# A change to a kernel

A Trainium2 kernel in Tile. Each change is traced through the code before it is run; then its result is given, and at the end why.

## The inputs

From the reference program:

~~~python
D_MODEL = 1024
BATCH = 1
SEQ = 256
DEPTH = 2
BRANCH_WIDTH = 512
N_BRANCHES = 3
SWA_Q_HEADS = 8
SWA_KV_HEADS = 2
SWA_GROUP = SWA_Q_HEADS // SWA_KV_HEADS
SWA_HEAD_DIM = BRANCH_WIDTH // SWA_Q_HEADS
WINDOW = 128
N_BUCKETS = 32
MAX_DISTANCE = 128
CONV_CHANNELS = BRANCH_WIDTH
CONV_WIDTH = 31
MLA_HEADS = 8
MLA_Q_RANK = 256
MLA_KV_RANK = 128
MLA_NOPE_DIM = 64
MLA_ROPE_DIM = 32
MLA_V_DIM = BRANCH_WIDTH // MLA_HEADS
ROPE_THETA = 10000.0
Q_BLOCK = 128
D_FF = 4 * D_MODEL
EPS = 1e-6
NEG_INF = -1e30
IN_SPLIT_SIZES = (
    SWA_Q_HEADS * SWA_HEAD_DIM,
    SWA_KV_HEADS * SWA_HEAD_DIM,
    SWA_KV_HEADS * SWA_HEAD_DIM,
    2 * CONV_CHANNELS,
    MLA_Q_RANK,
    MLA_KV_RANK,
    MLA_ROPE_DIM,
    N_BRANCHES * D_MODEL,
)
IN_COLS = sum(IN_SPLIT_SIZES)
IN_SPLIT_POINTS = tuple(sum(IN_SPLIT_SIZES[: i + 1]) for i in range(len(IN_SPLIT_SIZES) - 1))
DEPTH_2 = 1
GRID_W = 64
CTX_LEN = 256
H_RET = 4
RET_DK = 128
RET_DV = 128
RET_W = H_RET * RET_DV
def setup_inputs(seed=0):
    out = dict(first_inputs(seed))
    for name, value in second_inputs(seed + 1).items():
        if name != "x":
            out[name + "_2"] = value
    return out
def setup_inputs(seed=0):
    import zlib
    import numpy as np
    out = dict(_drawn_inputs(seed))
    spreads = {}
    factors = {'swa_sinks': 5.902,
     'g_q_norm': 4.025,
     'g_kv_norm': 3.303,
     'b_conv_ln': 3.579,
     'norm_mix_post_2': 4.203,
     'norm_ffn_post_2': 6.246,
     'gdn_a_log_2': 2.812,
     'ret_gn_w_2': 4.008,
     'gdn_norm_w_2': 4.677}
    for name, (base, spread) in spreads.items():
        noise = np.random.default_rng([zlib.crc32(name.encode()), seed]).standard_normal(out[name].shape)
        drawn = base * np.exp(spread * noise) if base else spread * noise
        out[name] = jnp.asarray(drawn.astype(out[name].dtype))
    for name, factor in factors.items():
        out[name] = (out[name] * factor).astype(out[name].dtype)
    return out
~~~

## The kernel

This version passes the check below. Parts that the changes do not touch are left out, as marked.

~~~python
import math
from collections import deque
from contextlib import ExitStack
import numpy as np
import concourse.bass as bass
import concourse.tile as tile
from concourse import mybir
F32 = mybir.dt.float32
F32R = mybir.dt.float32r
BF16 = mybir.dt.bfloat16
I32 = mybir.dt.int32
AF = mybir.ActivationFunctionType
# ... lines 13 to 15 left out
P = 128
D = 1024
S = 256
KD = D // P
# ... lines 20 to 24 left out
def _t5_thresholds():
    t = list(range(16))
# ... lines 27 to 29 left out
    for j in range(16, 32):
        t.append(int(n[np.argmax(large >= j)]))
    return t
NE = 64
# ... lines 34 to 39 left out
SHD = 2
TIERS = ((0, 128), (12, 64), (40, 32))
ORDER = (0, 2, 0, 0, 1, 1, 0, 1, 1, 0, 1, 2, 0, 1, 1, 2)
CST = {"cst3": ["iota", "r63", "glt", "lt3", "c63"], "cst": ["ident", "cols"], "cstm": ["mca", "mca2", "mband", "dup"],
       "cst2": ["le", "ge", "lt", "gt", "id32"] + [f"{a}{1 << i}" for i in range(5) for a in "lu"]
       + ["ropec", "ropes", "ip1", "rip", "dfw", "dbw", "cols2"]}
def _consts():
    c = {}
    i = np.arange(P)
    c["ident"] = np.eye(P)
# ... lines 50 to 60 left out
        same = r // (2 * s) == j // (2 * s)
# ... lines 62 to 83 left out
    cols = np.zeros((P, 8))
    cols[:, 0] = np.array([t5[j] for j in range(32)] * 4)
    cols[:, 1] = i
    cols[:, 2] = i % 64
    r = i % 64
    f = np.exp(np.float32(-math.log(10000.0)) * np.arange(16, dtype=np.float32) / np.float32(16)).astype(np.float32)
    cols[:, 3] = f[r % 16]
    cols[:, 4] = np.where(r < 32, 0.25, 0.0)
    cols[:, 5] = np.where(r < 32, PI / 2, 0.0)
    cols[:, 6] = np.where(r < 32, 1.0, np.where(r < 48, -1.0, 1.0))
    cols[:, 7] = i % 32
    c["cols"] = cols
    dup = np.zeros((P, P))
    for kk in range(64):
        dup[kk, 64 + kk % 32] = 1.0
        dup[kk, 96 + kk % 32] = 1.0
# ... lines 100 to 102 left out
        at = 0
# ... lines 104 to 114 left out
def _layout(inp):
# ... lines 116 to 128 left out
    at = 0
    for l in range(DEPTH):
        for n in VEC_L:
# ... lines 132 to 134 left out
            vec.append(m)
# ... lines 136 to 138 left out
        vec.append(m)
# ... lines 140 to 142 left out
        vec.append(m)
    voff["g_final"] = at
    vec.append(_cols(a["g_final"]))
# ... lines 146 to 166 left out
    vec, at = [], 0
    for n, m in (("c", _cols(a["c_2"][0])), ("c_ctx", _cols(a["c_ctx_2"])), ("b_mod", _cols(a["b_mod_2"][0])),
# ... lines 169 to 178 left out
        vec.append(m)
# ... lines 180 to 193 left out
    o["w_gu"] = np.ascontiguousarray(gu.transpose(0, 2, 1, 3)).reshape(NE, P, KD * 512)
    dn = a["w_down_2"][0].reshape(NE, 2, P, 2, 512)
    o["w_ed"] = np.ascontiguousarray(dn.transpose(0, 2, 3, 1, 4)).reshape(NE, P, 2048)
    return o, off, voff
class Kern:
    def __init__(self, tc, A, coff, voff, out, dbg=None):
        self.tc, self.nc, self.A, self.coff, self.voff, self.out = tc, tc.nc, A, coff, voff, out
        self.dbg = dbg
        self.mp = self.wlo = None
        self.es = ExitStack()
        self.pre = deque()
        self.scr = tc.nc.dram_tensor("scratch", (NE, P, 2), F32).ap()
    def dump(self, name, ap):
        if self.dbg is not None and name in self.dbg:
            self.nc.sync.dma_start(self.dbg[name], ap)
    @staticmethod
    def drain(*gens):
        for g in gens:
            for _ in g:
                pass
    @staticmethod
    def lockstep(*gens):
        gens = list(gens)
        while gens:
            for g in list(gens):
# ... lines 219 to 226 left out
    def merge(*streams):
        live = [[g, 0, n] for g, n in streams]
        while live:
# ... lines 230 to 234 left out
    def mm(self, out, l, r, start, stop):
        return self.nc.tensor.matmul(out, l, r, start=start, stop=stop)
    def mm3(self, out, L, R, n, start=True, stop=True):
        for k in range(n):
            for i, (l, r) in enumerate(((0, 0), (0, 1), (1, 0))):
                self.mm(out, L[l](k), R[r](k), start and i == 0 and k == 0, stop and i == 2 and k == n - 1)
    def act(self, out, in_, f, **kw):
        self.nc.scalar.activation(out, in_, f, **kw)
    def tt(self, out, a, b, op, eng=None):
        (eng or self.nc.vector).tensor_tensor(out, a, b, op)
    def ts(self, out, a, s1, op0, s2=None, op1=None, eng=None):
        e = eng or self.nc.vector
        if op1 is None:
            return e.tensor_scalar(out, a, s1, None, op0)
        return e.tensor_scalar(out, a, s1, s2, op0, op1)
    def stt(self, out, a, s, b, op0, op1):
        self.nc.vector.scalar_tensor_tensor(out, a, s, b, op0, op1)
    def split(self, hi, lo, src, lo_eng=None):
        self.act(hi, src, AF.Copy)
        self.tt(lo, src, hi.bitcast(F32), ALU.subtract, lo_eng)
# ... lines 255 to 260 left out
    def wload(self, src, n, pre=True):
        if pre and self.pre:
            return self.pre.popleft()
# ... lines 264 to 266 left out
        self.split(hi[:, :n], lo[:, :n], raw[:, :n], self.wlo)
        return hi[:, :n], lo[:, :n]
    def pd(self):
        return self.psd.tile([P, 512], F32, name="pd", tag="pd", bufs=3)
    def pm(self):
        return self.psm.tile([P, 512], F32, name="pm", tag="pm", bufs=4)
# ... lines 273 to 277 left out
    def c(self, name):
        part, o, n = self.coff[name]
        return self.cst[part][:, o:o + n]
    def setup(self, ctx, part, wctx):
# ... lines 282 to 296 left out
        for i in range(0, KD * S, 512):
            nc.sync.dma_start(x[:, i:i + 512], A["xT"][:, i:i + 512])
            if i < 1024 and part != "moe":
                self.pre.append(self.wload(A["w_q0"][i // 512], WCH, False))
        nc.scalar.dma_start(self.cst["cst"], A["cst"])
        self.ident = self.c("ident")
# ... lines 303 to 316 left out
    def rope_tables(self, ap):
        nc, cp, pq = self.nc, self.cp1, self.pq
        cols = self.c("cols")
        fr, ph, pi2, sg = cols[:, 3:4], cols[:, 4:5], cols[:, 5:6], cols[:, 6:7]
# ... lines 321 to 344 left out
    def t5_bias(self, tp):
# ... lines 346 to 348 left out
        first = tp.tile([P, 1], F32, name="first")
        th = self.c("cols")[:, 0:1]
        self.ts(first, th, 0.0, ALU.not_equal)
        dl = tp.tile([P, 8], F32, name="dl")
        self.ts(dl, rb[:, 1], first, ALU.mult)
# ... lines 354 to 366 left out
        for b in range(2):
            nk = 32 if b == 0 else 64
            ng = 4 * nk
            for h0 in range(0, nk, 16):
                n = tp.tile([P, 16, P], I32, name="n", bufs=2)
                self.tt(n, self.pq[:, None, b * P:(b + 1) * P].to_broadcast([P, 16, P]),
                        pk[:, b * 32 + h0:b * 32 + h0 + 16][:, :, None].to_broadcast([P, 16, P]),
                        ALU.subtract, nc.gpsimd)
                oh = tp.tile([P, 16, P], BF16, name="oh", bufs=2)
# ... lines 376 to 385 left out
    def rsqrt(self, src, n, scale, eps, sm=None):
# ... lines 387 to 392 left out
        for _ in range(3):
# ... lines 394 to 397 left out
    def rows(self, cols, dst):
        ps = self.pm()
        for t in range(2):
            self.mm(ps[:, t * P:(t + 1) * P], cols[:, t:t + 1].to_broadcast([P, P]), self.ident, True, True)
        self.act(dst, ps[:, :S], AF.Copy)
        return dst
    def rstd(self, sqs, n, name, dst=None):
        ps = self.pst_()
        for t in range(2):
            for k, sq in enumerate(sqs):
# ... lines 408 to 410 left out
    def rstd_rows(self, sqs, n, tmp):
        ps = self.pm()[:, 0:S]
        for k, sq in enumerate(sqs):
# ... lines 414 to 426 left out
    def dense_g(self, src, kt, nt, X, cb, m=P, kparts=1, per=1, pair=2):
        full = not isinstance(X, (tuple, list))
        ps = None
        for f in range(nt):
            if f % pair == 0:
                ps = self.pd()
# ... lines 433 to 456 left out
    def attend(self, mp, b, h0, score, evac, sink, vtok, vcol, Y):
# ... lines 458 to 466 left out
        st = mp.tile([P, 4, 4], F32, name="st", tag="st", bufs=2)
        nc.vector.tensor_reduce(st[:, 0], sc[:, :, :nk], AX.X, ALU.max)
        if sink is not None:
            sk = sink[:, h0:h0 + 4]
            self.tt(st[:, 0], st[:, 0], sk, ALU.max)
        self.ts(st[:, 1], st[:, 0], -1.0, ALU.mult)
        for h in range(4):
            self.act(sc[:, h, :nk], sc[:, h, :nk], AF.Exp, bias=st[:, 1, h:h + 1], accum_out=st[:, 2, h:h + 1])
        if sink is not None:
            self.tt(st[:, 0], sk, st[:, 0], ALU.subtract)
            self.act(st[:, 0], st[:, 0], AF.Exp)
            self.tt(st[:, 2], st[:, 2], st[:, 0], ALU.add)
        nc.vector.reciprocal(st[:, 3], st[:, 2])
        yield
        for h in range(4):
            self.act(sc[:, h, :nk], sc[:, h, :nk], AF.Copy, scale=st[:, 3, h:h + 1])
        pT = mp.tile([P, 2, 4, P], F32, name="pT", tag="pT", bufs=2)
        for kt in range(b + 1):
            ps = self.pm()
            for h in range(4):
                nc.tensor.transpose(ps[:, h * P:(h + 1) * P], sc[:, h, kt * P:(kt + 1) * P], self.ident)
            self.act(pT[:, kt], ps.rearrange("p (h q) -> p h q", h=4), AF.Copy)
            yield
        ps = self.pm()
# ... lines 491 to 498 left out
        self.split(Y[0][:, j:j + 2, b * P:(b + 1) * P], Y[1][:, j:j + 2, b * P:(b + 1) * P], o)
    def mix(self, l, XG, r):
        tp = lambda n: self.tc.tile_pool(name=f"{n}{l}", bufs=1, reuse_waits="tile")
        with tp("q") as qp:
            Q = self.queries(l, XG, r, qp)
# ... lines 504 to 520 left out
    def ff(self, l, XM, r, fp, res):
        for hf in range(2):
            H = self.hilo("H", 16, fp)
            def cb_up(f, ps, nf):
# ... lines 525 to 527 left out
                self.split(H[0][:, f:f + 2], H[1][:, f:f + 2], t)
            yield from self.dense_g(lambda i: self.A[f"w_up{l}"][hf * 16 + i], KD, 16, XM, cb_up)
            last = l == DEPTH - 1
            if hf:
                res["X"] = None if last else self.hilo("X", KD)
                res["acc"] = [self.acc_() for _ in range(2 if last else 1)]
            def cb_dn(f, ps, nf):
                t = self.ap.tile([P, 2, S], F32, name="bt", tag="bt", bufs=2)
                self.tt(t, self.two(ps), r[:, None, :].to_broadcast([P, 2, S]), ALU.mult)
# ... lines 537 to 548 left out
    def queries(self, l, XG, r, qp):
        nc, A, two = self.nc, self.A, self.two
        rb = r[:, None, :].to_broadcast([P, 2, S])
        qT = qp.tile([P, 4, S], F32, name="qT")
        kk = qp.tile([P, 2, S], F32, name="kk")
        vT = qp.tile([P, S], F32, name="vT")
        def cb_q(f, ps, nf):
# ... lines 556 to 558 left out
            for g in range(2):
                for hf in range(2):
                    self.tt(kk[hf * 64:(hf + 1) * 64, g, :], ps[g * 64:(g + 1) * 64, 0:S], r[g * 64:(g + 1) * 64], ALU.mult)
# ... lines 562 to 564 left out
        ps = self.pm()
        for t in range(2):
            nc.tensor.transpose(ps[:, t * P:(t + 1) * P], vT[:, t * P:(t + 1) * P], self.ident)
        self.act(vtok.rearrange("p a b -> p (a b)"), ps[:, :2 * P], AF.Copy)
        return r, rb, qT, kk, vtok
    def mixer(self, l, XG, Q, mp):
        nc, ap, A = self.nc, self.ap, self.A
        two = self.two
        r, rb, qT, kk, vtok = Q
# ... lines 574 to 590 left out
        def score_a(b, h, o):
            hp = (h % 2) * 64
            self.mm(o, qT[hp:hp + 64, h // 2, b * P:(b + 1) * P], kk[hp:hp + 64, h // 4, 0:P * (b + 1)], True, True)
# ... lines 594 to 606 left out
        def latents():
# ... lines 608 to 611 left out
            rq.append(self.rstd([sq[:, 0], sq[:, 1]], 256, f"rq{l}")[1])
# ... lines 613 to 616 left out
            self.split(C[0], C[1], cq)
# ... lines 618 to 626 left out
        def gates(n, gs, f):
            g = mp.tile([P, 2, S], F32, name="gb", tag="gb", bufs=NGB)
            gs.append(g)
            return gate(n, f, 2, g)
        def branch(n, Y, f, gate):
            def cb(_, ps, nf):
# ... lines 633 to 638 left out
                if n == 2:
                    self.split(M[0][:, f:f + 2], M[1][:, f:f + 2], m[:, f:f + 2])
# ... lines 641 to 645 left out
        def cb_uq(f, ps, nf):
            self.tt(qc[:, f:f + 2], two(ps), rq[0][:, None, :].to_broadcast([P, 2, S]), ALU.mult)
        def score_c(b, h, o):
            self.mm(o, qc[:, h, b * P:(b + 1) * P], kc[:, h, 0:P * (b + 1)], True, True)
        def evac_c(b, h, ps, dst):
            m = self.c("mca2" if b else "mca")
            self.tt(dst, ps, m[:, None, :].to_broadcast([P, 2, P * (b + 1)]), ALU.add)
        def latent():
# ... lines 654 to 658 left out
            self.act(kc[64:128], ps[64:128, None, 0:S].to_broadcast([64, 8, S]), AF.Copy)
            wk = self.wload(A[f"w_uk{l}"][0], 1024)
            for h0 in range(0, 8, 2):
                ps = self.pd()
# ... lines 663 to 668 left out
            vc.append(mp.tile([P, 4, S], F32, name="vc", tag="vc").rearrange("p (a b) t -> p a (b t)", a=2))
            for t in range(2):
                ps = self.pd()
# ... lines 672 to 685 left out
        ps = self.pm()
# ... lines 687 to 699 left out
        for j in range(4):
# ... lines 701 to 704 left out
            self.split(yb[0][:, j], yb[1][:, j], cv[:, j])
# ... lines 706 to 731 left out
    def modulation(self, js, mp):
        nc = self.nc
        for j in js:
            for hf in range(2):
                acc = [mp.tile([P, 512], F32, name=f"acc{a}", tag=f"acc{a}") for a in range(2 if j < 2 else 1)]
                for k in range(KD):
# ... lines 738 to 740 left out
                    for a, x in reversed(list(enumerate(acc))):
# ... lines 742 to 748 left out
                for a, x in enumerate(acc):
# ... lines 750 to 757 left out
        if 0 in js:
# ... lines 759 to 798 left out
    def tr4(self, dst, srcs, scale=None):
        ps = self.pm()
        for i, x in enumerate(srcs):
            self.nc.tensor.transpose(ps[:, i * P:(i + 1) * P], x, self.ident)
# ... lines 803 to 809 left out
    def rope2(self, dst, ps, f, scale, pool):
        C, Sn = (self.c(n)[:, None, :].to_broadcast([P, 2, S]) for n in ("ropec", "ropes"))
# ... lines 812 to 832 left out
        ps = self.pst_()
# ... lines 834 to 841 left out
    def state_features(self, X, base, pool, rope, F):
# ... lines 843 to 869 left out
        F["be"] = base.tile([P, 2, 8], F32, name="be")
        def cb_ab(f, ps, nf):
# ... lines 872 to 874 left out
            for t in range(2):
                self.nc.tensor.transpose(pt[:, t * 16:(t + 1) * 16], ab[:, t * P:(t + 1) * P], self.ident[0:16, 0:16])
# ... lines 877 to 880 left out
    def gdn_gates(self, p3, la, be, pool):
# ... lines 882 to 886 left out
        self.tt(x, p3[:, :, 0:8], self.v("2dtb", None, 0, 8)[:, None, :].to_broadcast([P, 2, 8]), ALU.add)
# ... lines 888 to 901 left out
        self.stt(la, e, -1.0, al[:, None, :].to_broadcast([P, 2, 8]), ALU.mult, ALU.mult)
    def b4(self, x):
        return x[:, :, None].to_broadcast([P, 4, P])
# ... lines 905 to 917 left out
    def gdn_prep(self, F, d, n, pool, kk, qk, G):
        nc = self.nc
        la, be = F["la"][:, n, d * 4:d * 4 + 4], F["be"][:, n, d * 4:d * 4 + 4]
        tri = self.c("ge" if d else "le")
        gp = self.pm()
        for h in range(4):
            self.mm(gp[:, h * P:(h + 1) * P], la[:, h:h + 1].to_broadcast([P, P]), tri, True, True)
# ... lines 925 to 934 left out
        G["egl"], G["tail"], G["neb"], G["be"], G["eg"] = gc[:, 2], gc[:, 3], gc[:, 4], be, gc[:, 5]
# ... lines 936 to 942 left out
        self.tt(T, E, kk, ALU.mult)
# ... lines 944 to 951 left out
        m4 = lambda name, p=slice(0, P): self.c(name)[p, None, :].to_broadcast([p.stop - p.start, 4, 32])
        b32 = [slice(i, i + 32) for i in range(0, P, 32)]
        X, Y, C = (pool.tile([P, 4, 32], F32, name=n, tag=n, bufs=2) for n in ("iX", "iY", "iC"))
# ... lines 955 to 964 left out
        for s in (2, 4, 8, 16):
# ... lines 966 to 971 left out
            yp = self.pm()
            for h in range(4):
                for a in b32:
                    self.mm(yp[a, h * 32:(h + 1) * 32], C[a, h], Y[a, h], True, True)
            self.tt(Y, Y, q4(yp[:, 0:P]), ALU.subtract)
# ... lines 977 to 980 left out
        B = slice(64 * d, 64 * d + 64)
# ... lines 982 to 1000 left out
        A = slice(64 - B.start, 128 - B.start)
# ... lines 1002 to 1013 left out
    def gdn_step(self, F, G, n, s_old, s_new, pool, o):
# ... lines 1015 to 1029 left out
        if s_new is not None:
            sp = self.pm()
            vt = pool.tile([P, 4, P], F32, name="vt", tag="gr", bufs=2)
            self.tt(vt, vn, self.b4(G["tail"]), ALU.mult, self.nc.gpsimd)
# ... lines 1034 to 1055 left out
    def context(self, c2):
        nc, A = self.nc, self.A
        tp = lambda n: self.tc.tile_pool(name=n, bufs=1, reuse_waits="tile")
        with tp("cb") as base:
            with tp("c1") as pool:
                X = self.hilo("Xc", KD, pool)
                cT = [pool.tile([P, 4, S], F32, name="cT", tag="fT", bufs=2) for _ in range(2)]
                for i, x in enumerate(cT):
# ... lines 1064 to 1070 left out
                for _ in range(PAD):
# ... lines 1072 to 1091 left out
    def gdn_preps(self, F, pool, out, G):
        def chunk(n):
            K = F["gkT"][:, :, n * P:(n + 1) * P]
            M = [(None, None)] * 2
            for i, m in enumerate((("gt", "lt"), ("le", "ge"))[:1 + out]):
# ... lines 1097 to 1103 left out
                for d in range(2):
                    self.tt(M[i][d], ks, self.c(m[d])[:, None, :].to_broadcast([P, 4, P]), ALU.mult, self.nc.gpsimd)
# ... lines 1106 to 1110 left out
    def dump_states(self):
        for i, a in enumerate("rg"):
            for d, b in enumerate("fb"):
                self.dump(f"init_{a}{b}", self.S[i][d].rearrange("p h e -> p (h e)"))
    def head_norm(self, o, mean, pool):
        st = pool.tile([P, 8], F32, name="hn", tag="hn", bufs=2)
        o8 = o.rearrange("p t h e -> p (t h) e")
        b = lambda x: x[:, :, None].to_broadcast([P, 8, P])
        if mean:
            self.nc.vector.tensor_reduce(st, o8, AX.X, ALU.add)
            self.ts(st, st, -1.0 / P, ALU.mult)
            self.tt(o8, o8, b(st), ALU.add)
# ... lines 1123 to 1134 left out
        ps = self.pst_()
# ... lines 1136 to 1151 left out
    def mixer2(self, r1, r12, rffn):
        nc, A, two, x = self.nc, self.A, self.two, self.xT
        tp = lambda n: self.tc.tile_pool(name=n, bufs=1, reuse_waits="tile")
        with tp("mb") as base:
# ... lines 1156 to 1161 left out
            X = self.hilo("X", KD)
            with tp("m1") as pool:
# ... lines 1164 to 1188 left out
                for n in range(2):
                    sl = slice(n * P, (n + 1) * P)
# ... lines 1191 to 1196 left out
                    for d in range(2):
                        q = pool.tile([P, 4, P], F32, name="rqd", tag="rqd", bufs=2)
                        self.tt(q, F["rqT"][:, :, sl], self.rQ[d], ALU.mult, nc.gpsimd)
                        qd.append(q)
# ... lines 1201 to 1208 left out
            with tp("m2") as pool:
                G = {}
                new = [pool.tile([P, 4, P], F32, name=f"sg{d}", tag=t, bufs=1) for d, t in enumerate(("kkmgt", "kkmlt"))]
# ... lines 1212 to 1230 left out
    def logits_x(self):
# ... lines 1232 to 1235 left out
        ps = self.pm()
        for k in range(KD):
            self.mm(ps[:, 128:192], self.f_b[:, k:k + 1].to_broadcast([P, P]), wr[:, k], k == 0, k == KD - 1)
# ... lines 1239 to 1246 left out
    def mix_out(self, X, ro, go, rg, gz, gates, pool, rffn, wr, lx):
        nc, A, two, x = self.nc, self.A, self.two, self.xT
        gates.append(pool.tile([P, 8, S], F32, name="gates1"))
# ... lines 1250 to 1252 left out
        for o, w, g, nm in ((ro, "2gn_w", rg, "yr"), (go, "2gdn_w", gz, "yg")):
            y = self.hilo(nm, 4, pool)
            for h in range(4):
                ps = self.pm()
                for t in range(2):
                    nc.tensor.transpose(ps[:, t * P:(t + 1) * P], o[:, t, h], self.ident)
                t = pool.tile([P, S], F32, name="yt", tag="yt", bufs=2)
                self.stt(t, ps[:, 0:S], self.v(w, None, h), g[:, h], ALU.mult, ALU.mult)
                self.split(y[0][:, h], y[1][:, h], t)
            Y.append(y)
# ... lines 1263 to 1265 left out
        for b in range(2):
            def cbm(f, ps, nf, b=b):
# ... lines 1268 to 1274 left out
                self.split(M[0][:, f:f + 2], M[1][:, f:f + 2], mm_[:, f:f + 2])
# ... lines 1276 to 1283 left out
        def cbo(f, ps, nf):
# ... lines 1285 to 1301 left out
            else:
                last.extend(t)
        self.dense(lambda i: A["w_o2"][i], KD, KD, M, cbo, pair=1)
        acc = [self.pst_()] + [self.pm()] * 2
        for i in range(3):
            for t in range(2):
                c = slice(t * P, (t + 1) * P)
# ... lines 1309 to 1332 left out
        with self.tc.issue_after(sc.ins):
            for k in range(0, KD, 2):
                o = og[:, k:k + 2]
                e = nc.gpsimd if k >= KPOOL else nc.vector
                self.tt(o, o, r1[:, None, :].to_broadcast([P, 2, S]), ALU.mult, e)
                self.tt(x[:, k:k + 2], x[:, k:k + 2], o, ALU.add, e)
        self.dump("xm", x.rearrange("p k t -> p (k t)"))
    def moe(self, r):
        tc = self.tc
        with ExitStack() as es:
            pool = lambda n: tc.tile_pool(name=n, bufs=1, reuse_waits="tile")
            self.rp = es.enter_context(tc.tile_pool(name="ring", bufs=1, side="right", reuse_waits="tile"))
# ... lines 1345 to 1348 left out
            X = self.y().bitcast(F32).rearrange("p i (k s) -> p (i k) s", k=4)
            with pool("moea") as a:
# ... lines 1351 to 1353 left out
                with tc.issue_after(self.ranked):
                    down = self.shared(X, a)
            with pool("moeb") as b:
                self.mb = b
                self.experts(down)
# ... lines 1359 to 1361 left out
        t = self.rp.tile([P, WCH], F32, name="ring", tag="ring", bufs=NRING)
        self.nc.sync.dma_start(t[:, :src.shape[-1]], src)
        return t[:, :src.shape[-1]]
    def ffn_input(self, r, X):
        x = self.xT
        for k in range(0, KD, 2):
            self.tt(X[:, k:k + 2], x[:, k:k + 2], r[:, None, :].to_broadcast([P, 2, S]), ALU.mult, self.nc.gpsimd if k >= KPOOL else None)
# ... lines 1369 to 1371 left out
            for t in range(2):
                for j in range(2):
                    c = (t * 2 + j) * P
                    self.nc.tensor.transpose(ps[:, c:c + P], X[:, k + j, t * P:(t + 1) * P], self.ident)
            hi, lo = (self.tok[:, i, :, k * P:(k + 2) * P] for i in range(2))
            self.split(hi, lo, ps.rearrange("p (t f) -> p t f", t=2))
    def route(self, rt):
        nc, mp = self.nc, self.mp
        s = self.sc
        b = rt.tile([P, 2, NE], F32, name="biased")
        self.tt(b, s, self.v("2rbias", None, 0, NE)[:, None, :].to_broadcast([P, 2, NE]), ALU.add)
# ... lines 1383 to 1393 left out
        for t in range(2):
            o = gs[:, t, None, :].to_broadcast([P, 8, 8])
            m = gs[:, t, :, None].to_broadcast([P, 8, 8])
            self.tt(c1[:, t], o, m, ALU.is_gt)
            self.tt(c2[:, t], o, m, ALU.is_equal)
# ... lines 1399 to 1405 left out
        for t in range(2):
            g8 = lambda x: x[:, t].rearrange("p (g e) -> p g e", g=8)
            bc = lambda x: x[:, t, :, None].to_broadcast([P, 8, 8])
# ... lines 1409 to 1421 left out
        ps = self.pm()
# ... lines 1423 to 1437 left out
        self.ts(perm, self.c("iota")[0:NE, 0:NE], pos, ALU.is_equal)
        po = self.pm()
        self.mm(po[0:1, 0:NE], self.c("cols")[0:NE, 1:2], perm, True, True)
# ... lines 1441 to 1444 left out
        at = [(j, 128) for j in range(PRE + 1)] + [t for t in TIERS[1:]]
        for i, (j, n) in enumerate(at):
# ... lines 1447 to 1450 left out
        slot = rt.tile([P, 2, NE], F32, name="slot")
# ... lines 1452 to 1461 left out
        for x in (slot, w):
            pt = self.pm()
            for t in range(2):
                nc.tensor.transpose(pt[0:NE, t * P:(t + 1) * P], x[:, t], self.ident)
            y = rt.tile([NE, S], F32, name="swT", tag="swT", bufs=2)
            self.act(y, pt[0:NE, 0:S], AF.Copy)
            swT.append(y)
        pt = self.pm()
        self.mm(pt[0:NE, 256:512], perm, swT[0], True, True)
        self.slT = mp.tile([NE, S], BF16, name="slT")
        self.act(self.slT, pt[0:NE, 256:512], AF.Copy)
        for t in range(2):
            self.mm(pt[:, t * NE:(t + 1) * NE], swT[0][:, t * P:(t + 1) * P], perm, True, True)
            self.mm(pt[:, 128 + t * NE:128 + (t + 1) * NE], swT[1][:, t * P:(t + 1) * P], perm, True, True)
        self.sl = mp.tile([P, 2, NE], F32, name="sl")
        self.act(self.sl.rearrange("p t e -> p (t e)"), pt[:, 0:128], AF.Copy)
        self.ws = mp.tile([P, 2, NE], F32, name="ws")
        nc.vector.tensor_copy(self.ws.rearrange("p t e -> p (t e)"), pt[:, 128:256])
        self.w3 = mp.tile([P, 3, 2, NE], BF16, name="w3")
        rest = self.ws
        for i in range(3):
            nc.vector.tensor_copy(self.w3[:, i], rest)
            if i < 2:
                nr = rt.tile([P, 2, NE], F32, name="wr", tag="wr", bufs=2)
                self.tt(nr, rest, self.w3[:, i], ALU.subtract)
                rest = nr
        self.idb = mp.tile([NE, NE], BF16, name="idb")
        self.act(self.idb, self.ident[0:NE, 0:NE], AF.Copy)
        self.ranked = ranked.ins
        self.dump("sl", self.sl.rearrange("p t e -> p (t e)"))
        self.dump("ws", self.ws.rearrange("p t e -> p (t e)"))
    def shared(self, X, pool):
        hs = self.mp.tile([P, 2, S], F32, name="hs")
        def cb(f, ps, nf):
            t = pool.tile([P, S], F32, name="st", tag="st", bufs=2)
            self.act(t, ps[:, 0:S], AF.Tanh, scale=0.5)
            self.stt(t, t, 1.0, ps[:, 0:S], ALU.add, ALU.mult)
            self.stt(hs[:, f // 2], t, 0.5, ps[:, S:2 * S], ALU.mult, ALU.mult)
        self.dense(lambda i: self.A["w_sh"][i], KD, 4, X, cb)
        def down(hf):
            wd = self.ring(self.A["w_shd"][hf])
            for t in range(2):
                ps = self.pm()
                for k in range(2):
                    self.mm(ps, hs[:, k, t * P:(t + 1) * P], wd[:, k * 512:(k + 1) * 512], k == 0, k == 1)
                self.add_out(t, hf, ps)
        return [lambda hf=hf: down(hf) for hf in range(2)]
    def y(self):
        return self.mp.tile([P, 2, D], F32R, name="y", tag="y", bufs=3)
    def xg(self):
        return self.mp.tile([P, KD, S], F32, name="xg", tag="xg", bufs=2)
    def gather(self, j0, n):
        ns = S // n
        st = {"j0": j0, "ns": ns}
        def onehot():
            st["x"] = self.xg()
            st["P"] = self.mb.tile([P, 2, S], F32R, name="oh", tag="oh", bufs=2)
            for t in range(2):
                self.tt(st["P"][:, t].rearrange("p (e s) -> p e s", e=n), self.c("iota")[:, None, 0:ns].to_broadcast([P, n, ns]),
                        self.sl[:, t, j0:j0 + n][:, :, None].to_broadcast([P, n, ns]), ALU.is_equal)
            st["Pb"] = self.mb.tile([P, 2, S], BF16, name="ohb", tag="ohb", bufs=2)
            self.act(st["Pb"], st["P"].bitcast(F32), AF.Copy)
        def part(k):
            ps = self.pm()
            for j in range(2):
                for i in range(2):
                    for t in range(2):
                        self.mm(ps[:, j * S:(j + 1) * S], self.tok[:, i, t, (k + j) * P:(k + j + 1) * P], st["P"][:, t],
                                i == 0 and t == 0, i == 1 and t == 1)
            self.act(st["x"][:, k:k + 2], self.two(ps), AF.Copy)
        return st, [onehot] + [lambda k=k: part(k) for k in range(0, KD, 2)]
    def expert(self, U, i):
        j = U["js"][i]
        if j < PRE:
            return slice(j, j + 1)
        if i not in U["reg"]:
            U["reg"][i] = self.nc.values_load(self.ids[0:1, j:j + 1], engines=[mybir.EngineType.SP], min_val=0, max_val=NE - 1,
                                              skip_runtime_bounds_check_because="a permutation of 0..63")
        return bass.ds(U["reg"][i], 1)
    def expert_w(self, name, e, c):
# ... lines 1542 to 1631 stand in the diff
        self.stt(t, t, 1.0, ps[:, 0:S], ALU.add, ALU.mult)
        self.ts(t, t, w, ALU.mult, 0.5, ALU.mult)
        h = self.mb.tile([P, S], F32, name="h", tag="h", bufs=2)
        self.tt(h, t, ps[:, S:2 * S], ALU.mult)
        return h
    def add_out(self, t, hf, ps):
        o = self.macc[:, t, hf * 512:(hf + 1) * 512]
        if (t, hf) in self.out_set:
            self.tt(o, o, ps, ALU.add)
        else:
            self.out_set.add((t, hf))
            self.act(o, ps, AF.Copy)
    def scatter(self, units):
        def part(t, hf):
            ps = self.pm()
            o = slice(hf * 512, (hf + 1) * 512)
            for m, U in enumerate(units):
                for i in range(2):
                    self.mm(ps, U["PT"][:, t * P:(t + 1) * P], U["y"][:, i, o], m == 0 and i == 0, m == len(units) - 1 and i == 1)
            self.add_out(t, hf, ps)
        return [lambda t=t, hf=hf: part(t, hf) for t in range(2) for hf in range(2)]
    def overflow(self):
        nc, tc, mp, mb = self.nc, self.tc, self.mp, self.mb
        flag = nc.values_load(self.ids[0:1, NE:NE + 1], min_val=0, max_val=512,
                              skip_runtime_bounds_check_because="a count of tokens")
        with tc.If(flag > 0):
            wo = mb.tile([P, 2, NE], F32, name="wo")
            for t in range(2):
                for (a, n), b in zip(TIERS, [t[0] for t in TIERS[1:]] + [NE]):
                    self.ts(wo[:, t, a:b], self.sl[:, t, a:b], 1.0 * n, ALU.is_ge)
            self.tt(wo, wo, self.ws, ALU.mult)
            sd = self.scr
            nc.sync.dma_start(sd.rearrange("e p t -> p t e"), wo)
            X = self.y().bitcast(F32).rearrange("p i (k s) -> p (i k) s", k=4)
            for k in range(KD):
                ps = self.pm()
                for i in range(2):
                    for t in range(2):
                        c = i * S + t * P
                        nc.tensor.transpose(ps[:, c:c + P], self.tok[:, i, t, k * P:(k + 1) * P].bitcast(F32), self.ident)
                self.act(X[:, k], ps[:, 0:S], AF.Copy)
                self.tt(X[:, k], X[:, k], ps[:, S:2 * S], ALU.add)
            with tc.For_i(0, NE, 1) as j:
                r = nc.values_load(self.ids[0:1, bass.ds(j, 1)], engines=[mybir.EngineType.SP], min_val=0, max_val=NE - 1,
                                   skip_runtime_bounds_check_because="a permutation of 0..63")
                e = bass.ds(r, 1)
                wc = mb.tile([P, 2], F32, name="wc2", tag="wc2", bufs=2)
                nc.sync.dma_start(wc, sd[bass.ds(j, 1)].rearrange("e p t -> (e p) t"))
                gu = [self.pd() for t in range(2)]
                for c in range(4):
                    w = self.expert_w("w_gu", e, c)
                    for kk in range(2):
                        k = 2 * c + kk
                        for t in range(2):
                            self.mm(gu[t], X[:, k, t * P:(t + 1) * P], w[:, kk * 512:(kk + 1) * 512], k == 0, k == KD - 1)
                hT = mb.tile([P, 2, S], F32, name="hTo")
                for t in range(2):
                    h = self.swiglu(gu[t], wc[:, t:t + 1])
                    ps = self.pm()
                    for k in range(2):
                        nc.tensor.transpose(ps[:, k * P:(k + 1) * P], h[:, k * P:(k + 1) * P], self.ident)
                    self.act(hT[:, :, t * P:(t + 1) * P], ps[:, 0:S].rearrange("p (k s) -> p k s", k=2), AF.Copy)
                for hf in range(2):
                    o = slice(hf * 512, (hf + 1) * 512)
                    w = self.expert_w("w_ed", e, hf)
                    for t in range(2):
                        ps = self.pm()
                        for k in range(2):
                            self.mm(ps, hT[:, k, t * P:(t + 1) * P], w[:, k * 512:(k + 1) * 512], k == 0, k == 1)
                        self.tt(self.macc[:, t, o], self.macc[:, t, o], ps, ALU.add)
            self.norm_out()
    def final_rows(self):
        self.gr = self.y().bitcast(F32)[:, 0]
        self.xt = self.xg().rearrange("p (t k) s -> p t (k s)", t=2)
        def gain(hf):
            ps = self.pm()
            for k in range(4):
                self.mm(ps[:, k * P:(k + 1) * P], self.g2[:, hf * 4 + k:hf * 4 + k + 1].to_broadcast([P, P]), self.ident, True, True)
            self.act(self.gr[:, hf * 512:(hf + 1) * 512], ps, AF.Copy)
        def x(t, hf):
            ps = self.pm()
            for k in range(4):
                self.nc.tensor.transpose(ps[:, k * P:(k + 1) * P], self.xT[:, hf * 4 + k, t * P:(t + 1) * P], self.ident)
            self.act(self.xt[:, t, hf * 512:(hf + 1) * 512], ps, AF.Copy)
        return [lambda hf=hf: gain(hf) for hf in range(2)] + [lambda t=t, hf=hf: x(t, hf) for t in range(2) for hf in range(2)]
    def norm_out(self):
        for t in range(2):
            st = self.mb.tile([P, 2], F32, name="fst", tag="fst", bufs=2)
            for hf in range(2):
                h = slice(hf * 512, (hf + 1) * 512)
                self.act(self.pd(), self.macc[:, t, h], AF.Square, accum_out=st[:, hf:hf + 1])
                self.tt(self.o[:, t, h], self.macc[:, t, h], self.gr[:, h], ALU.mult)
            self.tt(st[:, 0:1], st[:, 0:1], st[:, 1:2], ALU.add)
            r = self.rsqrt(st[:, 0:1], 1, 1.0 / D, EPS)
            for hf in range(2):
                h = slice(hf * 512, (hf + 1) * 512)
                self.stt(self.o[:, t, h], self.o[:, t, h], r, self.xt[:, t, h], ALU.mult, ALU.add)
                self.nc.sync.dma_start(self.out[0, t * P:(t + 1) * P, h], self.o[:, t, h])
    def run(self, part=None):
        nc, tc, A = self.nc, self.tc, self.A
        tp = lambda n: tc.tile_pool(name=n, bufs=1, reuse_waits="tile")
        with ExitStack() as ctx:
# ... lines 1734 to 1737 left out
            with wctx:
                if part != "moe":
# ... lines 1740 to 1756 left out
                    st = c2.tile([P, 2, 2, 4, P], F32, name="S", tag="S")
                    self.S = [[st[:, i, d] for d in range(2)] for i in range(2)]
                    self.rD, *self.rQ = [c2.tile([P, 4, P], F32, name=n, tag=f"t{i}") for i, n in enumerate(("rD", "rQ0", "rQ1"))]
# ... lines 1760 to 1769 left out
                else:
# ... lines 1771 to 1778 left out
                    cols = self.rstd([acc], D, "rffn", rffn)[0]
                    lx = self.logits_x()[1]
                    for t in range(2):
                        self.stt(self.sc[:, t], lx[:, t], cols[:, t:t + 1], lx[:, 2], ALU.mult, ALU.add)
# ... lines 1783 to 1804 left out
~~~

## The check

Each version is built for the chip and then run in the instruction-level simulator with its race detector on. The run must end, and the outputs must be finite and agree with the reference within bounds. A version can fail by a data race, a semaphore race, a deadlock, NaN or inf, wrong values, a read of memory that it has not written, or a refusal by the build. The simulator fills memory that was never written with NaN and refuses most reads of bytes that still belong to an earlier tile. Tile gives a tile its slot at its first write; tiles of one tag take their slots in the order in which the code first writes them, while other ready work may be reordered; a deadlock over slots is found when the kernel is built. The race detector takes semaphore waits and drains, with what follows from them, as order. Queue order serves between TensorE's matmuls and transposes, except in the row-tile case below; on another engine it does not order a compute instruction's write after an earlier compute instruction's read, whatever the distance. It also counts as data races, when nothing orders them, two engines on one PSUM bank and 32-partition quadrant, reads included; two matmuls from different row tiles of one tiling mode into one bank and quadrant; and two Pool instructions in which different Q7 cores both read or both write the same 16 partitions, the cores being counted from each operand's start partition. A wait on an engine's compute instruction covers its earlier compute instructions. Most reads of SBUF or PSUM bytes last written under another tensor's name are refused, padding included.

## Change 1, to the kernel above

~~~diff
--- before.py
+++ after.py
@@ -1542,90 +1542,103 @@
         return self.ring(self.A[name][e, :, c * WCH:(c + 1) * WCH].rearrange("e p c -> (e p) c"))
     def experts(self, first):
         tiers = [list(range(a, b, 256 // n)) for (a, n), b in zip(TIERS, [t[0] for t in TIERS[1:]] + [NE])]
-        order = []
+        groups = []
         for i in ORDER:
-            order.append((tiers[i].pop(0), 256 // TIERS[i][1]))
-        todo, tail, pend = deque(), deque(), []
-        def pump():
-            if tail:
-                tail.popleft()()
-            if todo:
-                todo.popleft()()
-        nxt = self.gather(*order[0])
-        todo.extend(nxt[1])
-        for g, (j0, n) in enumerate(order):
-            while todo:
-                todo.popleft()()
-            if g == SHD:
-                tail.extend(first)
-            if g == len(order) - 1:
-                tail.extend(self.final_rows())
-            st = nxt[0]
-            if g + 1 < len(order):
-                nxt = self.gather(*order[g + 1])
-                todo.extend(nxt[1])
-            nu = n // 2
-            for u in range(2):
-                U = {"js": list(range(j0 + u * nu, j0 + (u + 1) * nu)), "st": st, "s0": u * P, "reg": {}, "ps": self.pd()}
-                m = P // nu
-                for c in range(4):
-                    ws = [self.expert_w("w_gu", self.expert(U, i), c) for i in range(nu)]
-                    for kk in range(2):
-                        k = 2 * c + kk
-                        for i, w in enumerate(ws):
-                            s0 = U["s0"] + i * m
-                            self.mm(U["ps"][i * m:(i + 1) * m], st["x"][:, k, s0:s0 + m], w[:, kk * 512:(kk + 1) * 512], k == 0, k == KD - 1)
-                    pump()
-                    if nu == 1 or c % 2:
-                        pump()
-                    if nu == 4:
-                        pump()
-                tail.extend(self.tail(U))
-                pend.append(U)
-                if len(pend) == 2:
-                    tail.extend(self.scatter(pend))
-                    pend = []
-        while tail:
-            tail.popleft()()
+            groups.append((tiers[i].pop(0), 256 // TIERS[i][1]))
+        with self.tc.manual_schedule(engines={mybir.EngineType.PE}):
+            st, steps = self.gather(*groups[0])
+            for f in steps:
+                f()
+            units = []
+            todo, extra, out = deque(), deque(), deque()
+            def group(g, st):
+                j0, n = groups[g]
+                nu = n // 2
+                for u in range(2):
+                    units.append({"js": list(range(j0 + u * nu, j0 + (u + 1) * nu)), "st": st, "s0": u * P, "reg": {}})
+            group(0, st)
+            self.slots(units[0])
+            for i in range(2 * len(groups)):
+                U = units[i]
+                g, second = divmod(i, 2)
+                if not second and g + 1 < len(groups):
+                    st, steps = self.gather(*groups[g + 1])
+                    group(g + 1, st)
+                    todo.extend(steps)
+                if i == 2 * SHD:
+                    extra.extend(first)
+                if i == 2 * len(groups) - 4:
+                    extra.extend(self.final_rows())
+                self.gate_up(U)
+                self.hidden(U)
+                for _ in range(2 if second else 3):
+                    if todo:
+                        todo.popleft()()
+                if i + 1 < len(units):
+                    self.slots(units[i + 1])
+                self.turn(U)
+                for _ in range(2):
+                    if out:
+                        out.popleft()()
+                    if extra:
+                        extra.popleft()()
+                for hf in range(2):
+                    self.down(U, hf)
+                if second:
+                    out.extend(self.scatter(units[i - 1:i + 1]))
+            while out:
+                out.popleft()()
         self.o = self.xg().rearrange("p (t k) s -> p t (k s)", t=2)
         self.norm_out()
-    def tail(self, U):
+    def gate_up(self, U):
+        U["ps"] = self.pd()
+        n = len(U["js"])
+        m = P // n
+        for c in range(4):
+            ws = [self.expert_w("w_gu", self.expert(U, i), c) for i in range(n)]
+            for kk in range(2):
+                k = 2 * c + kk
+                for i, w in enumerate(ws):
+                    s0 = U["s0"] + i * m
+                    self.mm(U["ps"][i * m:(i + 1) * m], U["st"]["x"][:, k, s0:s0 + m], w[:, kk * 512:(kk + 1) * 512], k == 0, k == KD - 1)
+    def slots(self, U):
         nc, mp, n = self.nc, self.mb, len(U["js"])
         m = P // n
-        def onehot():
-            ps = self.pm()
-            j = U["js"][0]
-            for i in range(n):
-                self.mm(ps[i * m:(i + 1) * m, 0:S], self.idb[:, j + i:j + i + 1].to_broadcast([NE, m]), self.slT, True, True)
-            U["PT"] = mp.tile([P, S], F32R, name="PT", tag="PT", bufs=4)
-            c = {1: 1, 2: 2, 4: 7}[n]
-            self.ts(U["PT"], ps[:, 0:S], self.c("cols")[:, c:c + 1], ALU.is_equal)
-            q = ps[:, S:S + n]
-            for i in range(3):
-                for t in range(2):
-                    self.mm(q, U["st"]["Pb"][:, t, U["s0"]:U["s0"] + P], self.w3[:, i, t, j:j + n], i == 0 and t == 0, i == 2 and t == 1)
-            U["w"] = mp.tile([P, 1], F32, name="wc", tag="wc", bufs=3)
-            for i in range(n):
-                r = slice(i * m, (i + 1) * m)
-                nc.vector.tensor_copy(U["w"][r], q[r, i:i + 1])
-        def act():
-            U["h"] = self.swiglu(U["ps"], U["w"])
-        def trans():
-            ps = self.pm()
-            for k in range(2):
-                nc.tensor.transpose(ps[:, k * P:(k + 1) * P], U["h"][:, k * P:(k + 1) * P], self.ident)
-            U["hT"] = mp.tile([P, 2, P], F32, name="hT", tag="hT", bufs=2)
-            self.act(U["hT"].rearrange("p k s -> p (k s)"), ps[:, 0:S], AF.Copy)
+        ps = self.pm()
+        j = U["js"][0]
+        for i in range(n):
+            self.mm(ps[i * m:(i + 1) * m, 0:S], self.idb[:, j + i:j + i + 1].to_broadcast([NE, m]), self.slT, True, True)
+        U["PT"] = mp.tile([P, S], F32R, name="PT", tag="PT", bufs=4)
+        c = {1: 1, 2: 2, 4: 7}[n]
+        self.ts(U["PT"], ps[:, 0:S], self.c("cols")[:, c:c + 1], ALU.is_equal)
+        q = ps[:, S:S + n]
+        for i in range(3):
+            for t in range(2):
+                self.mm(q, U["st"]["Pb"][:, t, U["s0"]:U["s0"] + P], self.w3[:, i, t, j:j + n], i == 0 and t == 0, i == 2 and t == 1)
+        U["w"] = mp.tile([P, 1], F32, name="wc", tag="wc", bufs=3)
+        for i in range(n):
+            r = slice(i * m, (i + 1) * m)
+            nc.vector.tensor_copy(U["w"][r], q[r, i:i + 1])
+    def hidden(self, U):
+        U["h"] = self.swiglu(U["ps"], U["w"])
+    def turn(self, U):
+        ps = self.pm()
+        for k in range(2):
+            self.nc.tensor.transpose(ps[:, k * P:(k + 1) * P], U["h"][:, k * P:(k + 1) * P], self.ident)
+        U["hT"] = self.mb.tile([P, 2, P], F32, name="hT", tag="hT", bufs=2)
+        self.act(U["hT"].rearrange("p k s -> p (k s)"), ps[:, 0:S], AF.Copy)
+    def down(self, U, hf):
+        n = len(U["js"])
+        m = P // n
+        if hf == 0:
             U["y"] = self.y()
-        def down(hf):
-            yp = self.pm()
-            ws = [self.expert_w("w_ed", self.expert(U, i), hf) for i in range(n)]
-            for k in range(2):
-                for i, w in enumerate(ws):
-                    self.mm(yp[i * m:(i + 1) * m], U["hT"][:, k, i * m:(i + 1) * m], w[:, k * 512:(k + 1) * 512], k == 0, k == 1)
-            o = slice(hf * 512, (hf + 1) * 512)
-            self.split(U["y"][:, 0, o], U["y"][:, 1, o], yp)
-        return [onehot, act, trans] + [lambda hf=hf: down(hf) for hf in range(2)]
+        yp = self.pm()
+        ws = [self.expert_w("w_ed", self.expert(U, i), hf) for i in range(n)]
+        for k in range(2):
+            for i, w in enumerate(ws):
+                self.mm(yp[i * m:(i + 1) * m], U["hT"][:, k, i * m:(i + 1) * m], w[:, k * 512:(k + 1) * 512], k == 0, k == 1)
+        o = slice(hf * 512, (hf + 1) * 512)
+        self.split(U["y"][:, 0, o], U["y"][:, 1, o], yp)
     def swiglu(self, ps, w):
         t = self.mb.tile([P, S], F32, name="tg", tag="tg", bufs=2)
         self.act(t, ps[:, 0:S], AF.Tanh, scale=0.5)
~~~

### Trace

1. The diff, in order.
- `experts`: `order` becomes `groups`; `pump`/`tail` go; the body moves under `manual_schedule(engines={PE})`; a fixed loop over 32 units calls `gate_up`, `hidden`, gather steps, `slots` of the next unit, `turn`, `out`/`extra` steps, `down`. `final_rows()` is queued at `i == 28` instead of group 15. Tags touched include `xg` (2), `y` (3), `oh`/`ohb` (2), `PT` (4), `wc` (3), `pm` (4), `pd` (3), `ring`.
- `gate_up`: the old inline matmuls, `pd` tile, `ring` loads.
- `slots`, `hidden`, `turn`, `down`: the old `tail` closures as methods; `U["y"] = self.y()` moves from `trans` to `down` with `hf == 0`.

2. Group table. `tiers` gives tier 0: 0,2,…,10 (n=2), tier 1: 12,16,…,36 (n=4), tier 2: 40,48,56 (n=8). That is 6+7+3 = 16 groups, matching `ORDER`, so `i` runs 0..31, `2*len(groups)-4 = 28` and `2*SHD = 4`.

3. Does `units[i+1]` exist, and is its `Pb` written before `slots` reads it? At even `i`, `group(g+1, st)` appends two units before `slots(units[i+1])`. `gather` returns 1 + 4 steps. Even `i` pops three: `onehot`, `part(0)`, `part(2)`. Odd `i` pops two: `part(4)`, `part(6)`. At odd `i`, `slots(units[i+1])` reads `U["st"]["Pb"]` of group g+1, written by `onehot` at the even `i` before. `gate_up` of unit 2g+2 reads `st["x"][:, k]` for k 0..7, and `part(6)` ran at i=2g+1. Both reads have their writer.

4. Slots of `xg` in steady state (bufs=2). x(g+1) is first written by `self.act(st["x"][:, k:k + 2], …)` in `part(0)` at i=2g. x(g) is last read by `gate_up` at i=2g+1. x(g-1) was last read at i=2g-1. Live at i=2g: x(g), x(g+1). Two tiles in two slots.

5. Does `xt` fit into `xg` at the end? `final_rows` runs `self.xt = self.xg()` at i=28; the slot comes at first write. The queue is gain(0), gain(1), x(0,0), x(0,1), x(1,0), x(1,1), two popped per unit.
- i=28: `part(0)` first writes x15 (slot freed by x13, last read i=27). gain(0), gain(1) run.
- i=29: `gate_up(U29)` makes the last read of x14. Then `part(4)`, `part(6)`, then x(0,0) first writes `xt`. Live: x15, `xt`. It takes x14's slot, whose readers stand earlier on PE.
- i=30: x(1,0), x(1,1); `extra` is empty, so the missing `while extra` drain loses nothing.
- After the loop `self.o = self.xg()` takes x15's slot, last read at i=31.
No third `xg` tile is live at once.

6. Slots of `y` in steady state (bufs=3). yU is first written by `self.split(U["y"][:, 0, o], …)` in `down(U, 0)` at its own `i`. At odd `i`, `out.extend(self.scatter(units[i-1:i+1]))` adds four parts, each reading both units' `y`. Two parts pop per unit, before `down`.
- i=0: y0. i=1: y1, scatter(0,1) queued.
- i=2: parts (0,0), (0,1) pop; `down` writes y2. Live: y0, y1, y2.
- i=3: parts (1,0), (1,1) pop, ending y0 and y1; `down` writes y3.
Peak three, so the steady pattern uses every slot. The `X = self.y()` in `moe` is read by `shared`, called before `experts`.

7. Does `gr` add a fourth? `final_rows` has `self.gr = self.y().bitcast(F32)[:, 0]`, first written by `self.act(self.gr[:, hf*512:…], ps, AF.Copy)` and last read in `norm_out` by `self.tt(self.o[:, t, h], self.macc[:, t, h], self.gr[:, h], ALU.mult)`, after the loop.
- Entering i=28: y26, y27 are live; scatter(26,27) was queued at i=27.
- i=28, inner loop: `out` part (0,0), gain(0) first writes `gr`, `out` part (0,1), gain(1). Live: y26, y27, `gr`. All three slots are held.
- i=28, `down(U28, 0)`: the split first writes y28 and needs a fourth slot.
- y26 and y27 are released only after parts (1,0) and (1,1) of scatter(26,27), which the code issues at i=29. `gr` is released only after `norm_out`.
So y28's write must wait for PE work issued one unit later.

8. Can those two scatter parts run before the stall closes? On PE, between `down(U28, 0)` and part (1,1) at i=29, the `pm` tiles in write order are: down28/0, down28/1, `part(4)`, `part(6)`, `slots(U30)`, `turn(U29)`, scatter (1,0), x(0,0), scatter (1,1). `pm` has four slots. The down28/0 tile is released only by the split into y28 columns 0:512; the down28/1 tile only by the split into y28 columns 512:1024. Both are stuck, leaving two slots. Those two could cycle only if ScalarE and VectorE work written after the blocked split is moved ahead of it, among it the `part` copies, the `slots` compare, and `hidden(U29)`. `turn(U29)` writes hT29 (bufs=2) beside hT28, which the down28 matmuls have finished reading. Tile may reorder ready work on unpinned engines, so at i=28 an escape is possible, and this point alone is not certain.

9. The same count further on. Granting the escape, y28 lands after scatter(26,27) ends. `gr` now holds one slot to the end, leaving two.
- i=29: y29 takes the second. Live: `gr`, y28, y29.
- i=30: parts (0,0), (0,1) of scatter(28,29) pop; `down(U30, 0)` needs a slot for y30, again held until parts (1,0), (1,1) at i=31.
- Two `pm` slots stick on down30/0 and down30/1; `turn(U31)` and the two scatter parts need the other two in turn.
- i=31: y31 takes the remaining slot; the final four parts drain.
Each even unit from 28 on depends on the same hoisting. The Trainium skill's page "Advanced Engine Details and Errata" gives ScalarE and VectorE queues of depth 8, and its PSUM page states they are strict FIFO, so any escape must be fixed at build time: the copy `self.act(hi, src, AF.Copy)` into y28 stands in ScalarE's written order ahead of the `Tanh` of `hidden(U29)` and the `hT` copy, which `turn(U29)` and thereby the later scatter parts on the pinned PE order depend on. With only PE listed, the scheduler still chooses the order on the other engines. By the printed order the chain is a cycle: y28's split waits on scatter (1,1), which follows `turn(U29)` on PE, which waits on `hidden(U29)`, written after that split.

10. Was the old code different? It queued `final_rows` at group 15 into the single `tail`, after scatter(28,29) and before the tails of U30 and U31. `gr` then shared the tag with only y30, y31: three. The move to `i == 28` is what raises the count to four.

11. Remaining tags. `PT` (4): PT(i+1) is written at `i`; at i=3, `slots(U4)` comes before parts (1,0), (1,1) of scatter(0,1), so PT0, PT1, PT2, PT3 are live and PT4 is a fifth. `ts(U["PT"], …)` waits on those parts, which follow `turn(U3)` on PE. `slots` also issues the `q` matmuls into the same `pm` bank that this blocked compare reads; the bank tracker orders them after that read, and they stand on the pinned PE order ahead of `turn(U3)` and the scatter parts. The cycle: PT4 compare waits on scatter (1,1), which waits in PE order behind the `q` matmuls, which wait on the PT4 compare. This one does not depend on ScalarE or VectorE order. `wc` (3) and `pd` (3) peak at two.

12. Weighing. The `PT` cycle at i=3 is met first and holds with PE in written order; the `y` overflow at i=28 is a second, later cause of the same kind. No uninitialised read or illegal operand turned up. The forecast is a slot deadlock found at build.

Verdict before the run: it deadlocks (chance of passing: 10 in 100).

### Result

The version deadlocked.

~~~text
DeadlockException: Deadlock detected!
Tile PT_17431 (needed by I-17432, InstTensorScalarPtr from kernel.py::248) is waiting for a slot of tag 'PT' (without tag= or offset=, a tile's tag is its name) of pool 'moeb' (bufs=4); all of that tag's slots are held by PT_16971, PT_17032, PT_17110, PT_17257.
Tile oh_17937 (needed by I-17938, InstTensorTensor from kernel.py::244) is waiting for a slot of tag 'oh' (without tag= or offset=, a tile's tag is its name) of pool 'moeb' (bufs=2); all of that tag's slots are held by oh_17524, oh_17730.
Tile ohb_17733 (needed by I-17734, InstActivation from kernel.py::242) is waiting for a slot of tag 'ohb' (without tag= or offset=, a tile's tag is its name) of pool 'moeb' (bufs=2); all of that tag's slots are held by ohb_17230, ohb_17527.
Tile ring_17719 (needed by I-17720, InstDMACopy from kernel.py::1363) is waiting for a slot of tag 'ring' (without tag= or offset=, a tile's tag is its name) of pool 'ring' (bufs=25); all of that tag's slots are held by ring_17460, ring_17462, ring_17464, ring_17466, ring_17479, ring_17481, ring_17483, ring_17485, ring_17501, ring_17505, ring_17509, ring_17513, ring_17572, ring_17588, ring_17600, ring_17607, ring_17617, ring_17621, ring_17625, ring_17629, ring_17690, ring_17697, ring_17707, ring_17711, ring_17715.
If the tiles on a line above must be live at the same time, raise bufs= for their tag or give some of them another tag.
  line 1815, in kernel: nc, arrays = build(inputs)
  line 1810, in build: with tile.TileContext(nc) as tc:
~~~

## Trying a fix

Step 11: `PT_17431` is PT4, and `PT_16971` to `PT_17257` are PT0 to PT3; the `oh`, `ohb` and `ring` lines are later work stalled behind it. All four scatter parts must precede the next odd unit's `slots`, which also cures step 7's fourth `y`.

~~~diff
--- before.py
+++ after.py
@@ -1579,5 +1579,5 @@
                 self.turn(U)
                 for _ in range(2):
-                    if out:
+                    for _ in range(min(2, len(out))):
                         out.popleft()()
                     if extra:
~~~

Scatter now ends within the even unit. At `i` = 2 PT0 to PT3 are live, and PT0 and PT1 are free before PT4. At `i` = 28 y26, y27 and `gr` fill three slots, and both scattered tiles end before y28. `extra` still pops two per unit, so `xt` keeps its place after x14. No memory is added. A deadlock or race in the pinned PE order that the first one hid remains possible. Chance of passing: 80 in 100.

The patched version passed the check.

The run confirms that the patched version builds and passes the check; it was not run on a chip. The patch cures the `PT` fault and gives up the spreading of a pair's scatter over two units. The "next odd unit's `slots`" is the call made at odd `i`, which serves the next even unit; "must" is too strong, since a fifth slot also meets the count. The fourth `y` that the try counts as cured is a count in written order; no run showed a deadlock over it.

## Why change 1 failed

The rule is this: a tile takes its slot at its first write, and a slot is free only after the last use of its earlier tile. The earlier kernel kept to it because one `tail` queue put each pair's scatter parts ahead of the next pair's `onehot`, so in written order at most two `PT` tiles were live. Step 11's cycle on the pinned PE order does the rest.

On a chip. The build stops while the instructions are being ordered, so no program exists and nothing reaches a chip.

The trace in hindsight. The forecast was right, and step 11 decided it.

Step 12 goes too far in calling the `y` count "a second, later cause". Step 9's cycle holds only in the printed order, which the unpinned engines need not keep, as step 8 allows. The message names no `y` tile, and the patched version also shortens the lives of `y` tiles, so its pass does not test that count.

Step 10 is wrong in its last sentence: with `final_rows` queued at `i == 30` in the new loop, `gr` would still meet y28, y29 and y30 in written order. The scatter spread over two units raises the count; the patched version keeps `i == 28` and counts three. Step 11 overcounts in "`wc` (3) and `pd` (3) peak at two": inside the loop, in written order, `hidden(U)` makes the last read of both before the next tile of either tag is written, so each peaks at one. The verdict does not rest on this.

To carry over. When a change moves a tile's first write earlier or its last use later in a software pipeline, recount the live tiles of that tag at each trip against `bufs`. Where the count exceeds it, check whether the instructions that release a slot depend on the blocked write, through data or, as here, through a pinned PE order.
